# A change to a kernel

A Trainium2 kernel in raw Bass. Each change is traced through the code before it is run; then its result is given, and at the end why.

## The inputs

From the reference program:

~~~python
D_MODEL = 1024
BATCH = 1
SEQ = 128
DEPTH = 2
DEC_BATCH = 1
DEC_SEQ = 1024
PAST_LEN = 128
GRID_W = 64
N_BRANCH = 3
NA_HEADS = 8
NA_HEAD_DIM = 64
NA_WIDTH = NA_HEADS * NA_HEAD_DIM
NA_WIN_ROWS = 8
NA_WIN_COLS = 16
FNET_GROUPS = 4
FNET_GROUP_DIM = 128
FNET_WIDTH = FNET_GROUPS * FNET_GROUP_DIM
DIFF_HEADS = 4
DIFF_QK_DIM = 64
DIFF_V_DIM = 2 * DIFF_QK_DIM
DIFF_WIDTH = DIFF_HEADS * DIFF_V_DIM
BRANCH_WIDTH = 512
IN_WIDTH = 4 * NA_WIDTH + 2 * FNET_WIDTH + 4 * DIFF_WIDTH + N_BRANCH * D_MODEL
ROPE_BASE = 10000.0
EPS = 1e-6
Q_BLOCK = 128
NEG_INF = -1e30
kernel_name = "hybrid_diffusion_na_fnet_diffattn_step"
F32 = jnp.float32
_drawn_inputs = setup_inputs
def setup_inputs(seed: int = 0) -> dict:
    key = jax.random.key(seed)
    ks = jax.random.split(key, 24)
    n = jax.random.normal
    D = D_MODEL
    return {
        "x_prompt": n(ks[0], (BATCH, SEQ, D), F32),
        "x_sample": n(ks[1], (DEC_BATCH, DEC_SEQ, D), F32),
        "cache_na_k": n(ks[2], (DEC_BATCH, DEPTH, NA_HEADS, PAST_LEN, NA_HEAD_DIM), F32),
        "cache_na_v": n(ks[3], (DEC_BATCH, DEPTH, NA_HEADS, PAST_LEN, NA_HEAD_DIM), F32),
        "cache_diff_k": n(ks[4], (DEC_BATCH, DEPTH, DIFF_HEADS, PAST_LEN, 2 * DIFF_QK_DIM), F32),
        "cache_diff_v": n(ks[5], (DEC_BATCH, DEPTH, DIFF_HEADS, PAST_LEN, DIFF_V_DIM), F32),
        "c": n(ks[6], (DEC_BATCH, D), F32),
        "c_ctx": n(ks[7], (D,), F32),
        "norm_g": 1.0 + 0.02 * n(ks[8], (DEPTH, D), F32),
        "w_mod": 0.5 * D ** -0.5 * n(ks[9], (DEPTH, D, 3 * D), F32),
        "b_mod": 0.01 * n(ks[10], (DEPTH, 3 * D), F32),
        "w_in": D ** -0.5 * n(ks[11], (DEPTH, D, IN_WIDTH), F32),
        "na_rpb": 0.1 * n(ks[12], (DEPTH, NA_HEADS, 2 * NA_WIN_ROWS - 1, 2 * NA_WIN_COLS - 1), F32),
        "fnet_w": FNET_WIDTH ** -0.5 * n(ks[13], (DEPTH, FNET_WIDTH, FNET_WIDTH), F32),
        "diff_lq1": 0.1 * n(ks[14], (DEPTH, DIFF_QK_DIM), F32),
        "diff_lk1": 0.1 * n(ks[15], (DEPTH, DIFF_QK_DIM), F32),
        "diff_lq2": 0.1 * n(ks[16], (DEPTH, DIFF_QK_DIM), F32),
        "diff_lk2": 0.1 * n(ks[17], (DEPTH, DIFF_QK_DIM), F32),
        "diff_subln_g": 1.0 + 0.02 * n(ks[18], (DEPTH, DIFF_V_DIM), F32),
        "w_branch": BRANCH_WIDTH ** -0.5 * n(ks[19], (DEPTH, N_BRANCH, BRANCH_WIDTH, D), F32),
        "w_out": D ** -0.5 * n(ks[20], (DEPTH, D, D), F32),
        "final_g": 1.0 + 0.02 * n(ks[21], (D,), F32),
    }
def setup_inputs(seed=0):
    import zlib
    import numpy as np
    out = dict(_drawn_inputs(seed))
    spreads = {}
    factors = {'cache_na_k': 6.031,
     'cache_na_v': 5.075,
     'cache_diff_k': 4.796,
     'cache_diff_v': 4.496,
     'norm_g': 2.93,
     'b_mod': 4.14,
     'na_rpb': 39.32,
     'diff_lq1': 4.379,
     'diff_lk1': 5.297,
     'diff_lq2': 4.386,
     'diff_lk2': 6.101,
     'diff_subln_g': 8.0,
     'final_g': 7.519}
    for name, (base, spread) in spreads.items():
        noise = np.random.default_rng([zlib.crc32(name.encode()), seed]).standard_normal(out[name].shape)
        drawn = base * np.exp(spread * noise) if base else spread * noise
        out[name] = jnp.asarray(drawn.astype(out[name].dtype))
    for name, factor in factors.items():
        out[name] = (out[name] * factor).astype(out[name].dtype)
    return out
~~~

## The kernel

This version passes the check below. Parts that the changes do not touch are left out, as marked.

~~~python
import math
from collections import namedtuple
import numpy as np
import concourse.bass as bass
from concourse import mybir
F32 = mybir.dt.float32
F32R = mybir.dt.float32r
ALU = mybir.AluOpType
ACT = mybir.ActivationFunctionType
AX = mybir.AxisListType
P = 128
DEPTH = 2
D = 1024
KT = D // P
TL = 1024
TC = 128
T = TL + TC
TILES = T // P
LT = TL // P
CH = 384
NC = T // CH
PAST = 128
GW = 64
FIN_GROUPS = ((0, 2), (2, 6), (6, TILES))
WIN = 8
HEADS = 4
BW = 512
BK = BW // P
EPS = 1e-6
MODS = 3 * KT
# ... lines 31 to 33 left out
def fillers(l, ph, p):
    kinds = {"na": ("qkgvg", "qkgvg", "qkgvg", "ggggg"), "df": ("qgkgvg", "qkgvg", "qkgvg", "gggggg")}[ph][p]
    at = {"na": (0, 2, 4, 6), "df": (11, 14, 16, 18)}[ph][p]
    out = []
    for kind in kinds:
        if kind == "g":
            out.append(("g", l, "", at))
            at += 1
        else:
            out.append((kind, l, ph, p + 1))
    return out
def plan():
    out = []
# ... lines 47 to 54 stand in the diff
                out += [("z", l, ph, p)] + fillers(l, ph, p)
        out += [("b", l, "", i) for i in range(3 * KT)]
# ... lines 57 to 61 left out
CHUNK = {c: i for i, c in enumerate(STREAM)}
SPLIT = STREAM
# ... lines 64 to 69 stand in the diff
ZGATE_NO = {c: i for i, c in enumerate(c for c in UNIT_JOBS if c[0] == "z")}
def gate_no(c):
# ... lines 72 to 76 left out
        steps.append([units.pop(0) for _ in range(2 if t < more else 1)])
    return steps
GATES_NA = 11
# ... lines 80 to 85 left out
        steps.append([units.pop(0) for _ in range(2 if t in two else 1)])
# ... lines 87 to 89 left out
    for t, of in enumerate(df_steps(0, h)[1:]):
# ... lines 91 to 104 left out
    banks, before = {}, {}
    for l in range(DEPTH):
        for ph in ("na", "df"):
# ... lines 108 to 121 left out
BANK, BEFORE = unit_banks()
def chunk_k(c):
    return BK if c[0] in "wb" else KT
GH = TL // GW
# ... lines 126 to 137 left out
def build(nc, x_prompt, x_sample, cache_na_k, cache_na_v, cache_diff_k, cache_diff_v, cvec, norm_g, w_mod,
# ... lines 139 to 141 left out
    TB = T * 4
    TILE_B = P * 4
    class Place:
        def __init__(self, at):
            self.at = at
        def __call__(self, name, shape, dtype=F32):
            size = int(np.prod(shape[1:])) * 4
            t = nc.alloc_sbuf_tensor_at(name, shape, dtype, offset=self.at)
            self.at += (size + 31) // 32 * 32
            return t
    keep = Place(base)
    hhi = keep("hhi", [P, KT, T], F32R)
    hlo = keep("hlo", [P, KT, T], F32R)
# ... lines 155 to 172 left out
    y0 = keep.at
    arena0 = y0 + KT * TB
    TK = T + PAST
    pl = Place(arena0)
# ... lines 177 to 184 left out
    pl = Place(y0)
    xtok = pl("xtok", [P, TILES, D])
    wmod0 = nc.alloc_sbuf_tensor_at("wmod0", [P, 4, KT, MOD_GROUP * P], F32, offset=base)
    pl = Place(y0)
# ... lines 189 to 194 left out
    raw_at = pl.at
    qraw = pl("qraw", [P, T])
# ... lines 197 to 202 stand in the diff
    obuf = pl("obuf", [P, T])
# ... lines 204 to 209 stand in the diff
    mrow4 = pl("mrow4", [P, P])
    fold4 = pl("fold4", [P, 2])
# ... lines 212 to 214 left out
    assert pl.at <= nc.sbuf_usable_end, pl.at - nc.sbuf_usable_end
    pl = Place(na_at)
    zs2 = pl("zs2", [P, T])
    e1 = pl("e1", [P, 2, T])
# ... lines 219 to 251 stand in the diff
    oml = [branch_tiles("oml0", (y0 + TB, y0 + 3 * TB, base + 2 * TB, base + 3 * TB)),
           branch_tiles("oml1", [base + (8 + k) * TB for k in range(BK)]),
           branch_tiles("oml2", [y0 + (BK + k) * TB for k in range(BK)])]
    pl = Place(arena0 + KT * TB)
# ... lines 256 to 263 left out
    pl = Place(y0)
# ... lines 265 to 268 left out
    pl = Place(y0)
    lamraw = nc.alloc_sbuf_tensor_at("lamraw", [P, DEPTH, 4, 64], F32, offset=base + 4 * KT * MOD_GROUP * TILE_B)
    lammul = nc.alloc_sbuf_tensor_at("lammul", [P, DEPTH, 2, 64], F32, offset=base + 4 * KT * MOD_GROUP * TILE_B + DEPTH * 4 * 64 * 4)
    ps = nc.alloc_psum_tensor("ps", [P, 8, 512], F32)
    flat = ps[:].rearrange("p b n -> p (b n)")
    def group(g):
        return ps[:, 3 * g:3 * g + NC, 0:CH]
    def by_chunk(ap):
        return ap.rearrange("p (c n) -> p c n", n=CH)
    names = """bar setup_load m_load0 m_load1 m_load2 m_load3 mrow_done mrow_copied setup_done xtok_ready xtok_used w_load0 w_load1 w_hi w_lo w_used mod_used mod_ready
        sq_ready sq_added ss_done rstd_ready csil_ready cth_ready lprod_ready xtok_done t_ready hi_ready h_ready act_evac dve_evac th_ready bias_load mr_load mr_used mr_copied mr_done mr_added csilp_ready tab_load rope_load fg_load
        kc_load vc_load vc_hi vc_lo v_done v_hi v_lo x_hi x_split rope_done store k_store o_store g_store
        un_done u_evac z_tanh z_evac
        na_s na_b na_e na_p na_pt na_pth na_ptc na_pv na_o df_s df_m df_e df_p df_pt df_pth df_ptc df_pv df_o
        f_store u_pair pair_copied folded x_done q_done q_copied f_hi f_lo f_ctx
        sqo_ready sso_done sso_read rso_ready out_ready o_load0 o_load1 o_hi o_lo g_load0 g_load1 g_load2 y_added
        x_load0 x_load1 y_hi y_lo fin_tr fin_rs fin_y fin_st0 fin_st1""".split()
    S = namedtuple("Semaphores", names)(*[nc.alloc_semaphore(n) for n in names])
    w_load, o_load, x_load = (S.w_load0, S.w_load1), (S.o_load0, S.o_load1), (S.x_load0, S.x_load1)
    m_load = (S.m_load0, S.m_load1, S.m_load2, S.m_load3)
    g_load = (S.g_load0, S.g_load1, S.g_load2)
    barriers = {}
    def barrier(eng):
        barriers[eng] = barriers.get(eng, 0) + 1
        eng.drain().then_inc(S.bar, 1)
        eng.wait_ge(S.bar, 5 * barriers[eng])
    evacs = {"act": S.act_evac, "dve": S.dve_evac}
    def evacuated(*c):
        who = ROUTE[c[0]]
        return evacs[who], sum(ROUTE[x[0]] == who for x in JOBS[:JOB_NO[c] + 1])
# ... lines 299 to 302 left out
    def unit_evac(c, n):
        if c[0] == "z":
            return S.z_evac, NC * ZGATE_NO[c] + n + 1
        return S.u_evac, NC * PLAIN_NO[c] + n + 1
# ... lines 307 to 314 left out
    with nc.Block() as block:
        @block.sync
        def _(sp):
            issued = [0]
            mods = [0]
            def weights_to(n_end):
                while issued[0] < min(n_end, len(STREAM)):
# ... lines 322 to 325 left out
                    src = weight(*c).rearrange("(k p) n -> p k n", p=P)
# ... lines 327 to 342 left out
            def keep_streaming(c):
                weights_to(CHUNK[c] + 3)
                kind, l, ph, p = c
                if kind == "g":
                    sp.wait_ge(*unit_evac(c, NC - 1))
                    src = na_gates[p % 2] if p < GATES_NA else gst
                    sp.dma_start(gates_dram[p], src[:]).then_inc(S.g_store, 16)
                if kind in "kv":
                    out = {"na": (new_na_k, new_na_v), "df": (new_diff_k, new_diff_v)}[ph]["kv".index(kind)]
                    src = kraw[:, TL + PAST:] if kind == "k" else vT[:, TL:]
# ... lines 353 to 362 left out
            def cached(l, ph, p, n):
                ck, cv = {"na": (cache_na_k, cache_na_v), "df": (cache_diff_k, cache_diff_v)}[ph]
                if p:
                    sp.wait_ge(S.x_split, 2 * n)
                sp.dma_start(kraw[:, TL:TL + PAST], ck[l, p]).then_inc(S.kc_load, 16)
                if p:
                    sp.wait_ge(S.vc_lo, n)
                sp.dma_start(vraw[:], cv[l, p]).then_inc(S.vc_load, 16)
# ... lines 371 to 384 left out
            for l in range(DEPTH):
# ... lines 386 to 393 left out
                for p in range(HEADS):
                    n, u = 2 * HEADS * l + p, l * HEADS + p
                    weights_to(CHUNK["z", l, "na", p] + 3)
                    if p + 1 < HEADS:
                        cached(l, "na", p + 1, n + 1)
                        if p:
                            sp.wait_ge(S.na_b, u * 2 * TILES)
                        sp.dma_start(bias[:, (p + 1) % 2], rpb[l, p + 1]).then_inc(S.bias_load, 16)
                    for j, c in enumerate(fillers(l, "na", p)):
                        weights_to(CHUNK[c] + 3)
# ... lines 404 to 432 stand in the diff
                    weights_to(CHUNK["z", l, "df", h] + 3)
                    if h + 1 < HEADS:
                        cached(l, "df", h + 1, n0 + h + 1)
                    if h:
                        sp.wait_ge(S.out_ready, l * HEADS + h)
                        sp.dma_start(outs_dram[2, h - 1], obuf[:]).then_inc(S.o_store, 16)
                    if h == HEADS - 1:
                        sp.wait_ge(S.x_split, 2 * (n0 + HEADS))
                        sp.wait_ge(S.v_done, 3 * (n0 + HEADS))
                        sp.wait_ge(S.vc_lo, n0 + HEADS)
                        sp.wait_ge(S.k_store, 32 * (n0 + HEADS))
# ... lines 444 to 447 left out
                def gate_load(i):
# ... lines 449 to 451 left out
                    sp.dma_start(gth[:, i % 3, :], gates_dram[i]).then_inc(g_load[n % 3], 16)
                weights_to(CHUNK["b", l, "", 0] + 3)
                sp.wait_ge(S.df_pv, 5 * (l + 1) * HEADS)
                gate_load(0)
                gate_load(1)
                sp.wait_ge(S.sso_done, NC * (l + 1) * HEADS)
                out_load(BK)
                weights_to(CHUNK["b", l, "", 1] + 3)
                out_load(BK + 1)
                gate_load(2)
                for i in range(3 * KT):
                    weights_to(CHUNK["b", l, "", i] + 4)
                    if i == 2:
                        sp.wait_ge(S.out_ready, (l + 1) * HEADS)
                        sp.dma_start(outs_dram[2, HEADS - 1], obuf[:]).then_inc(S.o_store, 16)
                    if i < BK - 2:
                        out_load(BK + 2 + i)
                    if KT - 2 <= i < KT - 2 + BK:
                        sp.wait_ge(S.o_store, 16 * 2 * HEADS * (l + 1))
# ... lines 471 to 477 left out
                for m in range(KT):
                    weights_to(CHUNK["o", l, "", m] + 3)
                    if m >= 2:
                        sp.wait_ge(*evacuated("o", l, "", m - 2))
                        sp.dma_start(xold[:, m % 2, :], xs_dram[m]).then_inc(x_load[m % 2], 16)
                barrier(sp)
# ... lines 484 to 490 left out
        @block.tensor
# ... lines 492 to 509 stand in the diff
                    for step in between.get(k, ()):
                        step()
            def unit(c, n, k0=0, k1=KT):
                s, bank = SPLIT_NO[c], BANK[c, n]
                if k0 == 0:
                    if n == 0:
                        pe.wait_ge(S.w_lo, s + 1)
                    if BEFORE[c, n]:
                        pe.wait_ge(*unit_evac(*BEFORE[c, n]))
# ... lines 519 to 599 left out
            for l in range(DEPTH):
# ... lines 601 to 605 left out
                for p in range(HEADS):
# ... lines 607 to 652 left out
                    for t, units in enumerate(na_steps(l, p)):
# ... lines 654 to 664 left out
                            modulation_sums(MOD_STEPS * p + t)
# ... lines 666 to 714 stand in the diff
                    n, u = 2 * HEADS * l + HEADS + h, l * HEADS + h
                    n9, g0, o0 = u * TILES, u * (3 * LT + 1), u * 5
                    z, v = ("z", l, "df", h), ("v", l, "df", h)
# ... lines 718 to 803 left out
        def _(act):
            fn = nc.scalar.activation
            split = [0]
            def split_to(s_end):
                while split[0] < min(s_end, len(SPLIT)):
                    s = split[0]
                    n, kt = CHUNK[SPLIT[s]], chunk_k(SPLIT[s])
                    act.wait_ge(*loaded_no(n))
                    if s >= 2:
                        act.wait_ge(S.w_used, s - 1)
                    fn(whi[:, s % 2, 0:kt, :], wraw[:, n % 2, 0:kt, :], ACT.Copy).then_inc(S.w_hi, 1)
                    split[0] += 1
# ... lines 816 to 822 stand in the diff
                act.wait_ge(*unit_done(c, n))
                if kind == "z":
                    to = df_zs[p % 2] if ph == "df" else zs
                    fn(to[:, cols], src, ACT.Tanh, scale=0.5).then_inc(S.z_tanh, 1)
                elif kind == "g":
                    if n == 0:
                        at = gate_no(c)
                        if p >= GATES_NA:
                            act.wait_ge(S.g_store, 16 * at)
                        elif p >= 2:
                            act.wait_ge(S.g_store, 16 * (at - 1))
# ... lines 834 to 846 left out
            def raw_free(c, n):
                kind, l, ph, p = c
# ... lines 849 to 891 left out
            for l in range(DEPTH):
# ... lines 893 to 909 left out
                for p in range(HEADS):
# ... lines 911 to 938 left out
                    for t, units in enumerate(na_steps(l, p)):
# ... lines 940 to 944 left out
                        if l + 1 < DEPTH and t < MOD_STEPS:
                            act.wait_ge(S.mr_used, MOD_STEPS * p + t + 1)
                            fn(mrow4[:], ps[:, 5, 0:P], ACT.Copy).then_inc(S.mr_copied, 1)
# ... lines 948 to 950 left out
                            key_high(n + 1)
# ... lines 952 to 995 stand in the diff
                    fn(omh[i // BK][i % BK][:], branch_raw(i), ACT.Copy).then_inc(S.o_hi, 1)
# ... lines 997 to 999 left out
                def head_norm(u):
                    for c in range(NC):
                        act.wait_ge(S.sso_done, NC * u + c + 1)
                        fn(rso[:, c * CH:(c + 1) * CH], ps[:, 3 + c, 0:CH], ACT.Ln, bias=eps[:, 0:1],
# ... lines 1004 to 1010 stand in the diff
                act.wait_ge(S.rope_done, 2 * l * HEADS + 1)
                query_high()
                for i in range(NC):
# ... lines 1014 to 1016 left out
                for h in range(HEADS):
# ... lines 1018 to 1044 left out
                    value_high(n, 1, 2)
                    value_high(n, 2, 0)
# ... lines 1047 to 1052 stand in the diff
                    raw_free(*steps[0][0])
                    evacuate(*steps[0][0])
                    for t, units in enumerate(steps[1:]):
# ... lines 1056 to 1108 left out
        def _(dve):
# ... lines 1110 to 1137 left out
            for l in range(DEPTH):
# ... lines 1139 to 1175 left out
                def silu_unit(c, n):
                    _, _, ph, p = c
# ... lines 1178 to 1186 left out
                for p in range(HEADS):
# ... lines 1188 to 1190 left out
                    def biased(t, e):
                        nk, at = P * len(na_tiles(t)), bias_at(t)
# ... lines 1193 to 1232 left out
                    for t in range(TILES):
# ... lines 1234 to 1240 left out
                        if l + 1 < DEPTH and t < MOD_STEPS:
                            i = MOD_STEPS * p + t
                            dve.wait_ge(S.mr_done, i + 1)
# ... lines 1244 to 1285 stand in the diff
                                    omh[i // BK][i % BK][:].bitcast(F32), ALU.subtract).then_inc(S.o_lo, 1)
                def normed_head(u):
# ... lines 1288 to 1290 left out
                def gated_head(u):
                    dve.drain()
                    v.tensor_tensor(obuf[:], obuf[:], df_zs[u % 2][:], ALU.mult).then_inc(S.out_ready, 1)
                def rotated(x, part):
                    dve.drain()
# ... lines 1296 to 1308 left out
                for h in range(HEADS):
# ... lines 1310 to 1330 left out
                    def lows(t, g):
                        dve.wait_ge(S.df_pth, u * (3 * LT + 1) + 3 * t + g + 1)
                        w = min(4, TILES - 4 * g) if t < LT else 1
                        at = (slice(None), slice(4 * g, 4 * g + w), slice((t % 2) * P, (t % 2 + 1) * P))
# ... lines 1335 to 1383 left out
                for i in range(3 * KT):
                    b, m = divmod(i, KT)
                    n = l * 3 * KT + i
                    dve.wait_ge(g_load[n % 3], 16 * (n // 3 + 1))
                    dve.wait_ge(S.w_used, SPLIT_NO["b", l, "", i] + 1)
                    if i == 1:
                        dve.wait_ge(S.g_store, 16 * (l + 1) * 3 * KT)
                    if i == 3:
# ... lines 1392 to 1398 stand in the diff
                        v.tensor_tensor(ysum[:, m, :], ysum[:, m, :], out, ALU.add).then_inc(S.y_added, 1)
# ... lines 1400 to 1410 left out
                for m in range(KT):
# ... lines 1412 to 1418 stand in the diff
                        if lo == 0:
                            o, r = by_chunk(o), by_chunk(r)
                        x = v.scalar_tensor_tensor(out=o, in0=src, scalar=mul_g[:, m, j:j + 1], in1=r,
                                                   op0=ALU.mult, op1=ALU.add)
                    x.then_inc(S.dve_evac, 1)
                barrier(dve)
# ... lines 1425 to 1433 left out
        def _(pool):
            g_ = nc.gpsimd
            split = [0]
            def split_to(s_end):
                while split[0] < min(s_end, len(SPLIT)):
                    s = split[0]
                    n, kt = CHUNK[SPLIT[s]], chunk_k(SPLIT[s])
                    pool.wait_ge(S.w_hi, s + 1)
                    g_.tensor_tensor(wlo[:, s % 2, 0:kt, :], wraw[:, n % 2, 0:kt, :],
                                     whi[:, s % 2, 0:kt, :].bitcast(F32), ALU.subtract).then_inc(S.w_lo, 1)
                    split[0] += 1
# ... lines 1445 to 1459 left out
            for l in range(DEPTH):
# ... lines 1461 to 1466 left out
                def cached_low(n):
                    pool.wait_ge(S.vc_hi, n + 1)
                    g_.tensor_tensor(vlo[:, TILES, :], vraw[:], vhi[:, TILES, :].bitcast(F32), ALU.subtract
                                     ).then_inc(S.vc_lo, 1)
                n0 = 2 * HEADS * l
# ... lines 1472 to 1474 left out
                for p in range(HEADS):
# ... lines 1476 to 1478 left out
                    split_to(SPLIT_NO[cs[-1]] + 2)
                    if p + 1 < HEADS:
# ... lines 1481 to 1497 stand in the diff
                split_to(SPLIT_NO[fillers(l, "df", 0)[0]] + 1)
                key_low(n0)
# ... lines 1500 to 1538 left out
def window_tables(na_rpb):
# ... lines 1540 to 1542 left out
    for t in (0, 1, LT - 1):
# ... lines 1544 to 1548 left out
        at = slice(bias_at(t), bias_at(t) + len(tiles) * P)
# ... lines 1550 to 1559 left out
def kernel(x_prompt, x_sample, cache_na_k, cache_na_v, cache_diff_k, cache_diff_v, c, c_ctx, norm_g, w_mod, b_mod,
# ... lines 1561 to 1584 left out
    args = [nc.dram_tensor(n, a.shape, F32, kind="ExternalInput").ap() for n, a in ins.items()]
    args += [nc.dram_tensor(n, s, F32, kind="ExternalOutput").ap() for n, s in outs.items()]
    args.append(nc.dram_tensor("xs_dram", (KT, P, T), F32, kind="Internal").ap())
    args.append(nc.dram_tensor("outs_dram", (3, BK, P, T), F32, kind="Internal").ap())
    args.append(nc.dram_tensor("gates_dram", (3 * KT, P, T), F32, kind="Internal").ap())
# ... lines 1590 to 1595 left out
~~~

## The check

Each version is built for the chip and then run in the instruction-level simulator with its race detector on. The run must end, and the outputs must be finite and agree with the reference within bounds. A version can fail by a data race, a semaphore race, a deadlock, NaN or inf, wrong values, a read of memory that it has not written, or a refusal by the build. The simulator fills memory that was never written with NaN and refuses most reads of bytes that still belong to an earlier tile.

## Change 1, to the kernel above

~~~diff
--- before.py
+++ after.py
@@ -47,8 +47,7 @@
     for l in range(DEPTH):
         for ph in ("na", "fn", "df"):
             if ph == "fn":
-                out += [("u", l, ph, g) for g in range(HEADS)]
-                out += [(r, l, ph, m) for m in range(HEADS) for r in "zw"]
+                out += [(r, l, ph, m) for r in "uzw" for m in range(HEADS)]
                 continue
             out += [(r, l, ph, 0) for r in "qkv"]
             for p in range(HEADS):
@@ -64,6 +63,11 @@
 SPLIT_NO = {c: i for i, c in enumerate(SPLIT)}
 JOBS = [c for c in SPLIT if not in_units(c)]
 JOB_NO = {c: i for i, c in enumerate(JOBS)}
+FN_GROUP = {"u": (0, 1, 0, 0), "z": (0, 0, 0, 1), "w": (0, 1, 0, 1)}
+def bank_group(c):
+    return FN_GROUP[c[0]][c[3]] if c[0] in FN_GROUP else JOB_NO[c] % 2
+JOB_BEFORE = {c: next((x for x in JOBS[i - 1::-1] if bank_group(x) == bank_group(c)), None) if i else None
+              for i, c in enumerate(JOBS)}
 UNIT_JOBS = [c for c in SPLIT if in_units(c)]
 UNIT_NO = {c: i for i, c in enumerate(UNIT_JOBS)}
 PLAIN_NO = {c: i for i, c in enumerate(c for c in UNIT_JOBS if c[0] != "z")}
@@ -197,6 +201,7 @@
     kraw = pl("kraw", [P, TK])
     vT = pl("vT", [P, T])
     vraw = pl("vraw", [P, P])
+    gst_at = pl.at
     gst = pl("gst", [P, T])
     zs_at = pl.at
     zs = pl("zs", [P, T])
@@ -204,6 +209,7 @@
     stat = pl("stat", [P, 2, 8])
     na_at = pl.at
     gst2 = pl("gst2", [P, T])
+    bias_free = pl.at
     bias = pl("bias", [P, 2, 2, BIAS_W])
     mraw = pl("mraw", [P, KT, P])
     csilp = pl("csilp", [P, KT, 32])
@@ -219,33 +225,42 @@
     e2 = pl("e2", [P, T])
     aTh = pl("aTh", [P, LT + 1, 2 * P], F32R)
     aTl = pl("aTl", [P, LT + 1, 2 * P], F32R)
+    rope_at = pl.at
     cosT = pl("cosT", [P, TL])
     sinT = pl("sinT", [P, TL])
+    rope_end = pl.at
     xr = pl("xr", [P, T])
     xc = pl("xc", [P, TL])
     assert pl.at <= nc.sbuf_usable_end, pl.at - nc.sbuf_usable_end
     rso, sqo = xr, e2
     na_gates, df_zs = (gst, gst2), (zs, zs2)
     HK = TL // 4
-    pl = Place(y0)
+    raw = Place(raw_at)
+    tab_t = [raw(f"tab_t{j}", [P, 4, HK + 2]) for j in range(3)]
+    tab_c = raw("tab_c", [P, 2, P])
+    tab_x = raw("tab_x", [P, 2, P])
+    assert raw.at <= gst_at
+    pl = Place(bias_free)
+    tab_t.append(pl("tab_t3", [P, 4, HK + 2]))
     uT = pl("uT", [P, 2, T])
-    fth = pl("fth", [P, T])
-    fzs = pl("fzs", [P, T])
-    fout = pl("fout", [P, T])
-    tab_c = pl("tab_c", [P, 2, P])
-    tab_x = pl("tab_x", [P, 2, P])
-    tab_t = pl("tab_t", [P, 4, 4, HK + 2])
-    xcs = pl("xcs", [P, 4, 2, P])
+    fout = nc.alloc_sbuf_tensor_at("fout", [P, 2, T], F32, offset=pl.at - 2 * TB)
+    f_tiles = [y0 + k * TB for k in range(6)] + [pl.at, pl.at + TB]
+    xctx = nc.alloc_sbuf_tensor_at("xctx", [P, 2, P], F32, offset=y0 + 6 * TB)
+    pl.at += 2 * TB
+    ft = pl("ft", [P, T])
+    xcs = pl("xcs", [P, 2, 2, P])
+    qsb = pl("qsb", [P, 2, HK + 2])
+    assert pl.at <= rope_at
+    pl = Place(rope_end)
     xsum = pl("xsum", [P, 4, 2, P])
     xdif = pl("xdif", [P, 4, 2, P])
-    xctx = pl("xctx", [P, 2, P])
-    qsb = pl("qsb", [P, 2, HK + 2])
-    ft = pl("ft", [P, T])
-    fhi = pl("fhi", [P, HEADS, T], F32R)
-    flo = pl("flo", [P, HEADS, T], F32R)
     assert pl.at <= nc.sbuf_usable_end
+    pl = Place(gst_at)
+    fzs = [pl(f"fzs{m}", [P, T]) for m in range(HEADS)]
+    assert pl.at <= bias_free
     def branch_tiles(name, first):
         return [nc.alloc_sbuf_tensor_at(f"{name}{k}", [P, T], F32R, offset=a) for k, a in enumerate(first)]
+    fhi, flo = branch_tiles("fhi", f_tiles[:HEADS]), branch_tiles("flo", f_tiles[HEADS:])
     omh = [branch_tiles("omh0", (y0, y0 + 2 * TB, base, base + TB)),
            branch_tiles("omh1", [base + (4 + k) * TB for k in range(BK)]),
            branch_tiles("omh2", [y0 + k * TB for k in range(BK)])]
@@ -404,29 +419,32 @@
                         if l + 1 < DEPTH:
                             mod_to(MOD_STEPS * p + (3, 4, 6, 6, 6)[j])
                         keep_streaming(c)
+                        if p == HEADS - 1 and j == 0:
+                            sp.wait_ge(S.x_split, 2 * (n + 1))
+                            sp.wait_ge(S.v_done, 3 * (n + 1))
+                            sp.wait_ge(S.vc_lo, n + 1)
+                            sp.wait_ge(S.k_store, 32 * (n + 1))
+                            sp.wait_ge(S.na_b, u * 2 * TILES)
+                            sp.dma_start(tab_c[:], dft_c).then_inc(S.tab_load, 16)
+                            sp.dma_start(tab_x[:], dft_x).then_inc(S.tab_load, 16)
+                            for i in range(4):
+                                sp.dma_start(tab_t[i][:], dft_t[:, i]).then_inc(S.tab_load, 16)
                     sp.wait_ge(S.na_o, TILES * (u + 1))
                     sp.dma_start(outs_dram[0, p], obuf[:]).then_inc(S.o_store, 16)
-                sp.wait_ge(S.g_store, 16 * (l * 3 * KT + GATES_NA))
-                sp.wait_ge(S.k_store, 32 * (2 * HEADS * l + HEADS))
-                barrier(sp)
-                sp.wait_ge(S.o_store, 16 * (2 * HEADS * l + HEADS))
-                for out, src in ((tab_c[:], dft_c), (tab_x[:], dft_x), (tab_t[:], dft_t)):
-                    sp.dma_start(out, src).then_inc(S.tab_load, 16)
+                sp.wait_ge(*evacuated("u", l, "fn", 0))
+                sp.dma_start(cosT[:], rope[0]).then_inc(S.rope_load, 16)
+                sp.dma_start(sinT[:], rope[1]).then_inc(S.rope_load, 16)
+                n0 = 2 * HEADS * l + HEADS
                 for m in range(HEADS):
                     weights_to(CHUNK["w", l, "fn", m] + 4)
                     sp.wait_ge(*evacuated("w", l, "fn", m))
-                    sp.dma_start(outs_dram[1, m], fout[:]).then_inc(S.f_store, 16)
-                    if m == HEADS - 1:
-                        barrier(sp)
-                    sp.wait_ge(S.f_store, 16 * (l * HEADS + m + 1))
-                sp.dma_start(cosT[:], rope[0]).then_inc(S.rope_load, 16)
-                sp.dma_start(sinT[:], rope[1]).then_inc(S.rope_load, 16)
+                    sp.dma_start(outs_dram[1, m], fout[:, m % 2, :]).then_inc(S.f_store, 16)
+                    if m == 0:
+                        cached(l, "df", 0, n0)
                 def out_load(i):
                     if i >= BK + 2:
                         sp.wait_ge(S.o_lo, l * 3 * BK + i - 1)
                     sp.dma_start(branch_raw(i), outs_dram[i // BK, i % BK]).then_inc(o_load[i % 2], 16)
-                n0 = 2 * HEADS * l + HEADS
-                cached(l, "df", 0, n0)
                 for r in "qkv":
                     keep_streaming((r, l, "df", 0))
                 for h in range(HEADS):
@@ -492,18 +510,17 @@
         def _(pe):
             mm = nc.tensor.matmul
             def job(c, mhi, mlo, rows_ready=None, between={}):
-                s, j, kt = SPLIT_NO[c], JOB_NO[c], chunk_k(c)
-                mhi, mlo = ([x if c[0] == "b" else x[:, k, :] for k in range(kt) for x in (of[k] if c[0] == "b" else of,)]
-                            for of in (mhi, mlo))
+                s, at, kt = SPLIT_NO[c], 3 * bank_group(c), chunk_k(c)
+                mhi, mlo = ([of[k] if c[0] in "bw" else of[:, k, :] for k in range(kt)] for of in (mhi, mlo))
                 pe.wait_ge(S.w_lo, s + 1)
-                if j >= 2:
-                    pe.wait_ge(*evacuated(*JOBS[j - 2]))
+                if JOB_BEFORE[c]:
+                    pe.wait_ge(*evacuated(*JOB_BEFORE[c]))
                 for k in range(kt):
                     if rows_ready is not None:
                         pe.wait_ge(rows_ready[0], rows_ready[1] + k + 1)
                     for a, b in ((whi, mhi), (whi, mlo), (wlo, mhi)):
                         for n in range(NC):
-                            x = mm(ps[:, 3 * (j % 2) + n, 0:CH], a[:, s % 2, k, :], b[k][:, n * CH:(n + 1) * CH],
+                            x = mm(ps[:, at + n, 0:CH], a[:, s % 2, k, :], b[k][:, n * CH:(n + 1) * CH],
                                    start=(k == 0 and a is whi and b is mhi), stop=(k == kt - 1 and a is wlo))
                     if k == kt - 1:
                         x.then_inc(S.w_used, 1)
@@ -666,49 +683,70 @@
                         values(t)
                         if len(units) > 1:
                             unit(*units[1])
-                barrier(pe)
-                job(("u", l, "fn", 0), hhi, hlo)
-                pe.wait_ge(S.tab_load, 48 * (l + 1))
-                for g in range(HEADS):
+                def pair(g, j):
                     n = l * HEADS + g
-                    if g >= 1:
-                        pe.wait_ge(S.q_done, 2 * n)
-                        pe.wait_ge(S.f_ctx, n)
-                    if g + 1 < HEADS:
-                        job(("u", l, "fn", g + 1), hhi, hlo)
-                    pe.wait_ge(*evacuated("u", l, "fn", g))
-                    for j in range(5):
-                        if j >= 2:
-                            pe.wait_ge(S.folded, n * 5 + j - 1)
-                        for i, t in enumerate((j, j + 4) if j < 4 else (8,)):
-                            x = mm(ps[:, 6 + j % 2, 256 * i:256 * i + 256], uT[:, g % 2, t * P:(t + 1) * P],
-                                   tab_c[:].rearrange("p a b -> p (a b)"), start=True, stop=True)
-                        x.then_inc(S.u_pair, 1)
-                    pe.wait_ge(S.folded, n * 5 + 5)
-                    for i, bank in enumerate((3 * (g % 2), 3 * (g % 2) + 1, 3 * (g % 2) + 2, 6)):
+                    if j < 2 and g:
+                        pe.wait_ge(*((S.q_done, 2 * n), (S.f_ctx, n))[j])
+                    if j >= 2:
+                        pe.wait_ge(S.folded, n * 5 + j - 1)
+                    for i, t in enumerate((j, j + 4) if j < 4 else (8,)):
+                        x = mm(ps[:, 6 + j % 2, 256 * i:256 * i + 256], uT[:, g % 2, t * P:(t + 1) * P],
+                               tab_c[:].rearrange("p a b -> p (a b)"), start=True, stop=True)
+                    x.then_inc(S.u_pair, 1)
+                def over_channels(g):
+                    return {j + 2: (lambda j=j: pair(g, j),) for j in range(5)}
+                def over_tokens(g):
+                    n = l * HEADS + g
+                    pe.wait_ge(S.folded, n * 5 + 4)
+                    for i, bank in enumerate((3, 4, 5, 6)):
+                        if bank == 6:
+                            pe.wait_ge(S.folded, n * 5 + 5)
                         x_in, part = ((xsum, 0), (xsum, 1), (xdif, 0), (xdif, 1))[i]
                         width = (HK + 1) if i < 2 else HK
                         for j in range(4):
-                            x = mm(ps[:, bank, 0:width], x_in[:, j, part, :], tab_t[:, j, i, 0:width],
+                            x = mm(ps[:, bank, 0:width], x_in[:, j, part, :], tab_t[j][:, i, 0:width],
                                    start=(j == 0), stop=(j == 3))
                         x.then_inc(S.x_done, 1)
                     for i in range(2):
                         x = mm(ps[:, 7, 0:P], xctx[:, i, :], tab_x[:, i, :], start=(i == 0), stop=(i == 1))
                     x.then_inc(S.x_done, 1)
+                pe.wait_ge(*unit_evac(fillers(l, "na", HEADS - 1)[-1], NC - 1))
+                job(("u", l, "fn", 0), hhi, hlo)
+                pe.wait_ge(S.na_o, TILES * HEADS * (l + 1))
+                if l + 1 < DEPTH:
+                    pe.wait_ge(S.mr_added, MODS)
+                pe.wait_ge(S.tab_load, 96 * (l + 1))
+                pe.wait_ge(*evacuated("u", l, "fn", 0))
+                job(("u", l, "fn", 1), hhi, hlo, None, over_channels(0))
+                job(("u", l, "fn", 2), hhi, hlo)
+                pe.wait_ge(*evacuated("u", l, "fn", 1))
+                over_tokens(0)
+                job(("u", l, "fn", 3), hhi, hlo, None, over_channels(1))
+                pe.wait_ge(S.q_done, 2 * (l * HEADS + 1))
+                over_tokens(1)
+                pe.wait_ge(*evacuated("u", l, "fn", 2))
+                job(("z", l, "fn", 0), hhi, hlo, None, over_channels(2))
+                pe.wait_ge(S.q_done, 2 * (l * HEADS + 2))
+                over_tokens(2)
+                pe.wait_ge(*evacuated("u", l, "fn", 3))
+                job(("z", l, "fn", 1), hhi, hlo, None, over_channels(3))
+                pe.wait_ge(S.q_done, 2 * (l * HEADS + 3))
+                over_tokens(3)
+                job(("z", l, "fn", 2), hhi, hlo)
                 pe.wait_ge(S.q_done, 2 * (l + 1) * HEADS)
+                job(("z", l, "fn", 3), hhi, hlo)
                 pe.wait_ge(S.f_ctx, (l + 1) * HEADS)
+                pe.wait_ge(S.f_lo, (l + 1) * HEADS)
                 for m in range(HEADS):
-                    job(("z", l, "fn", m), hhi, hlo)
-                    if m == 0:
-                        pe.wait_ge(S.f_lo, (l + 1) * HEADS)
                     job(("w", l, "fn", m), fhi, flo)
-                barrier(pe)
                 def square_sums(u):
                     pe.wait_ge(S.sqo_ready, u + 1)
                     for c in range(NC):
                         mm(ps[:, 3 + c, 0:CH], ones[:], sqo[:, c * CH:(c + 1) * CH], start=True, stop=True
                            ).then_inc(S.sso_done, 1)
                 for r in "qkv":
+                    if r in "qk":
+                        pe.wait_ge(*evacuated("w", l, "fn", HEADS - 2 + "qk".index(r)))
                     for i in range(NC):
                         unit((r, l, "df", 0), i)
                 for h in range(HEADS):
@@ -816,7 +854,7 @@
             def projected(*c):
                 split_to(SPLIT_NO[c] + 2)
                 act.wait_ge(S.w_used, SPLIT_NO[c] + 1)
-                return group(JOB_NO[c] % 2)
+                return group(bank_group(c))
             def evacuate(c, n):
                 kind, l, ph, p = c
                 src, cols = ps[:, BANK[c, n], 0:CH], slice(n * CH, (n + 1) * CH)
@@ -952,44 +990,58 @@
                         for c, i in units:
                             raw_free(c, i)
                             evacuate(c, i)
-                barrier(act)
-                for g in range(HEADS):
+                def forward(g):
+                    u_in = projected("u", l, "fn", g)
+                    grid = uT[:, g % 2, 0:TL].rearrange("p (r c) -> p c r", c=GW)
+                    for i, (a, b) in enumerate(((0, 24), (24, 48), (48, GW))):
+                        fn(grid[:, a:b], u_in[:, i, 0:(b - a) * GH].rearrange("p (c r) -> p c r", r=GH), ACT.Copy)
+                    fn(uT[:, g % 2, TL:], u_in[:, 2, TL - 2 * CH:], ACT.Copy).then_inc(S.act_evac, 1)
+                def pair_copies(g, under):
+                    split_to(SPLIT_NO[under] + 2)
+                    for j in range(4):
+                        act.wait_ge(S.u_pair, 5 * (l * HEADS + g) + j + 1)
+                        fn(xcs[:, j % 2].rearrange("p a b -> p (a b)"), ps[:, 6 + j % 2, 0:256], ACT.Copy
+                           ).then_inc(S.pair_copied, 1)
+                def over_tokens(g):
                     n = l * HEADS + g
-                    if g == 0:
-                        act.wait_ge(S.o_store, 16 * (2 * HEADS * l + HEADS))
-                        act.wait_ge(S.k_store, 32 * (2 * HEADS * l + HEADS))
-                    for gg in ((0, 1) if g == 0 else (g + 1,) if g + 1 < HEADS else ()):
-                        u_in = projected("u", l, "fn", gg)
-                        grid = uT[:, gg % 2, 0:TL].rearrange("p (r c) -> p c r", c=GW)
-                        for i, (a, b) in enumerate(((0, 24), (24, 48), (48, GW))):
-                            fn(grid[:, a:b], u_in[:, i, 0:(b - a) * GH].rearrange("p (c r) -> p c r", r=GH), ACT.Copy)
-                        fn(uT[:, gg % 2, TL:], u_in[:, 2, TL - 2 * CH:], ACT.Copy).then_inc(S.act_evac, 1)
-                    for j in range(4):
-                        act.wait_ge(S.u_pair, 5 * n + j + 1)
-                        fn(xcs[:, j].rearrange("p a b -> p (a b)"), ps[:, 6 + j % 2, 0:256], ACT.Copy
-                           ).then_inc(S.pair_copied, 1)
                     for i in range(2):
                         act.wait_ge(S.x_done, 5 * n + 2 * i + 2)
                         w = (HK + 1) if i == 0 else HK
                         if g:
                             act.wait_ge(S.q_done, 2 * (n - 1) + i + 1)
-                        fn(qsb[:, i, 0:w], ps[:, 3 * (g % 2) + 1 if i == 0 else 6, 0:w], ACT.Copy).then_inc(S.q_copied, 1)
+                        fn(qsb[:, i, 0:w], ps[:, 4 if i == 0 else 6, 0:w], ACT.Copy).then_inc(S.q_copied, 1)
                     act.wait_ge(S.x_done, 5 * n + 5)
                     if g:
                         act.wait_ge(S.f_lo, n)
                     fn(ft[:, TL:], ps[:, 7, 0:P], ACT.Copy).then_inc(S.f_ctx, 1)
                     act.drain()
                     act.wait_ge(S.q_done, 2 * n + 2)
-                    fn(fhi[:, g, TL:], ft[:, TL:], ACT.Copy)
-                    fn(fhi[:, g, 0:TL].rearrange("p (c r) -> p c r", r=GH), ft[:, 0:TL].rearrange("p (r c) -> p c r", c=GW),
+                    fn(fhi[g][:, TL:], ft[:, TL:], ACT.Copy)
+                    fn(fhi[g][:, 0:TL].rearrange("p (c r) -> p c r", r=GH), ft[:, 0:TL].rearrange("p (r c) -> p c r", c=GW),
                        ACT.Copy).then_inc(S.f_hi, 1)
-                for m in range(HEADS):
+                def fn_gate(m):
                     g = projected("z", l, "fn", m)
-                    if m:
-                        act.wait_ge(*evacuated("w", l, "fn", m - 1))
-                    fn(by_chunk(fth[:]), g, ACT.Tanh, scale=0.5).then_inc(S.th_ready, 1)
-                    split_to(SPLIT_NO["w", l, "fn", m] + 3)
-                barrier(act)
+                    if m == 0:
+                        act.wait_ge(S.o_store, 16 * (2 * HEADS * l + HEADS))
+                        act.wait_ge(S.g_store, 16 * (l * 3 * KT + GATES_NA))
+                    fn(by_chunk(fzs[m][:]), g, ACT.Tanh, scale=0.5).then_inc(S.th_ready, 1)
+                forward(0)
+                pair_copies(0, ("u", l, "fn", 1))
+                forward(1)
+                forward(2)
+                over_tokens(0)
+                pair_copies(1, ("u", l, "fn", 3))
+                forward(3)
+                over_tokens(1)
+                pair_copies(2, ("z", l, "fn", 0))
+                fn_gate(0)
+                over_tokens(2)
+                pair_copies(3, ("z", l, "fn", 1))
+                fn_gate(1)
+                over_tokens(3)
+                fn_gate(2)
+                fn_gate(3)
+                split_to(SPLIT_NO["w", l, "fn", HEADS - 1] + 3)
                 def out_high(i):
                     n = l * 3 * BK + i
                     act.wait_ge(o_load[i % 2], 16 * (n // 2 + 1))
@@ -1004,7 +1056,6 @@
                            scale=1.0 / P).then_inc(S.sso_read, 1)
                     act.drain()
                     fn(rso[:], rso[:], ACT.Exp, scale=-0.5).then_inc(S.rso_ready, 1)
-                act.wait_ge(S.f_store, 16 * (l + 1) * HEADS)
                 for r in "qk":
                     for i in range(NC):
                         evacuate((r, l, "df", 0), i)
@@ -1047,6 +1098,8 @@
                     if h:
                         head_norm(u - 1)
                     evacuate(z, 1)
+                    if h == 0:
+                        act.wait_ge(S.f_store, 16 * (l + 1) * HEADS)
                     exps(0, 0)
                     exps(0, 1)
                     evacuate(z, 2)
@@ -1244,42 +1297,47 @@
                             v.tensor_scalar(modr[:, i, :], ps[:, 5, P:P + 2], bcol[:, l + 1, i:i + 1], None, ALU.add
                                             ).then_inc(S.mr_added, 1)
                         gated(t)
-                barrier(dve)
-                for g in range(HEADS):
+                def folds(g):
                     n = l * HEADS + g
-                    for j in range(5):
-                        if j < 4:
-                            dve.wait_ge(S.pair_copied, 4 * n + j + 1)
-                            hi = ps[:, 6 + j % 2, 256:512]
-                            lo = xcs[:, j].rearrange("p a b -> p (a b)")
-                            v.tensor_tensor(xsum[:, j].rearrange("p a b -> p (a b)"), lo, hi, ALU.add)
-                            v.tensor_tensor(xdif[:, j].rearrange("p a b -> p (a b)"), lo, hi, ALU.subtract
-                                            ).then_inc(S.folded, 1)
-                        else:
-                            dve.wait_ge(S.u_pair, 5 * n + 5)
-                            v.tensor_copy(xctx[:].rearrange("p a b -> p (a b)"), ps[:, 6, 0:256]).then_inc(S.folded, 1)
+                    for j in range(4):
+                        dve.wait_ge(S.pair_copied, 4 * n + j + 1)
+                        hi = ps[:, 6 + j % 2, 256:512]
+                        lo = xcs[:, j % 2].rearrange("p a b -> p (a b)")
+                        v.tensor_tensor(xsum[:, j].rearrange("p a b -> p (a b)"), lo, hi, ALU.add)
+                        v.tensor_tensor(xdif[:, j].rearrange("p a b -> p (a b)"), lo, hi, ALU.subtract
+                                        ).then_inc(S.folded, 1)
+                    dve.wait_ge(S.u_pair, 5 * n + 5)
+                    v.tensor_copy(xctx[:].rearrange("p a b -> p (a b)"), ps[:, 6, 0:256]).then_inc(S.folded, 1)
+                def over_tokens(g):
+                    n = l * HEADS + g
                     if g:
                         dve.wait_ge(S.f_lo, n)
                     for i in range(2):
-                        bank = 3 * (g % 2) + 2 * i
+                        bank = 3 + 2 * i
                         first = 1 if i == 0 else 0
                         w = (HK + 1) if i == 0 else HK
                         dve.wait_ge(S.q_copied, 2 * n + i + 1)
                         v.tensor_tensor(ft[:, i:i + 2 * w - 1:2], ps[:, bank, 0:w], qsb[:, i, 0:w], ALU.subtract)
                         v.tensor_tensor(ft[:, TL - 2 * first - i:TL // 2:-2], ps[:, bank, first:HK],
                                         qsb[:, i, first:HK], ALU.add).then_inc(S.q_done, 1)
+                def fn_gate(m):
+                    dve.wait_ge(S.th_ready, l * HEADS + m + 1)
+                    v.scalar_tensor_tensor(out=by_chunk(fzs[m][:]), in0=by_chunk(fzs[m][:]), scalar=1.0,
+                                           in1=group(bank_group(("z", l, "fn", m))), op0=ALU.add, op1=ALU.mult
+                                           ).then_inc(S.dve_evac, 1)
+                for g in range(HEADS):
+                    folds(g)
+                    if g >= 2:
+                        fn_gate(g - 2)
+                    over_tokens(g)
+                fn_gate(2)
+                fn_gate(3)
                 for m in range(HEADS):
-                    dve.wait_ge(S.th_ready, l * HEADS + m + 1)
-                    v.scalar_tensor_tensor(out=by_chunk(fzs[:]), in0=by_chunk(fth[:]), scalar=1.0,
-                                           in1=group(JOB_NO["z", l, "fn", m] % 2), op0=ALU.add, op1=ALU.mult
-                                           ).then_inc(S.dve_evac, 1)
-                    dve.drain()
                     dve.wait_ge(S.w_used, SPLIT_NO["w", l, "fn", m] + 1)
-                    if m:
-                        dve.wait_ge(S.f_store, 16 * (l * HEADS + m))
-                    v.tensor_tensor(by_chunk(fout[:]), group(JOB_NO["w", l, "fn", m] % 2), by_chunk(fzs[:]), ALU.mult
-                                    ).then_inc(S.dve_evac, 1)
-                barrier(dve)
+                    if m >= 2:
+                        dve.wait_ge(S.f_store, 16 * (l * HEADS + m - 1))
+                    v.tensor_tensor(by_chunk(fout[:, m % 2, :]), group(bank_group(("w", l, "fn", m))),
+                                    by_chunk(fzs[m][:]), ALU.mult).then_inc(S.dve_evac, 1)
                 def out_low(i):
                     dve.wait_ge(S.o_hi, l * 3 * BK + i + 1)
                     v.tensor_tensor(oml[i // BK][i % BK][:], branch_raw(i),
@@ -1392,7 +1450,7 @@
                         dve.wait_ge(S.o_store, 16 * 2 * HEADS * (l + 1))
                     out = ysum[:, m, :] if b == 0 else gth[:, i % 3, :]
                     v.scalar_tensor_tensor(out=by_chunk(out), in0=by_chunk(gth[:, i % 3, :]), scalar=1.0,
-                                           in1=group(JOB_NO["b", l, "", i] % 2), op0=ALU.add, op1=ALU.mult
+                                           in1=group(bank_group(("b", l, "", i))), op0=ALU.add, op1=ALU.mult
                                            ).then_inc(S.dve_evac, 1)
                     if b:
                         dve.drain()
@@ -1412,7 +1470,7 @@
                     n = l * KT + m
                     dve.wait_ge(S.w_used, SPLIT_NO["o", l, "", m] + 1)
                     dve.wait_ge(x_load[m % 2], 16 * (n // 2 + 1))
-                    g = group(JOB_NO["o", l, "", m] % 2)
+                    g = group(bank_group(("o", l, "", m)))
                     for src, lo, hi, j in ((g[:, 0:2], 0, 2 * CH, 0), (g[:, 2, 0:TL - 2 * CH], 2 * CH, TL, 0),
                                            (g[:, 2, TL - 2 * CH:], TL, T, 1)):
                         o, r = xT[:, m, lo:hi], xold[:, m % 2, lo:hi]
@@ -1481,17 +1539,15 @@
                         query_low(n + 1)
                         key_low(n + 1)
                     split_to(SPLIT_NO[cs[-1]] + 3)
-                barrier(pool)
                 for p in range(HEADS):
-                    split_to(SPLIT_NO["u", l, "fn", 0] + min(p, 2) + 3)
+                    split_to(SPLIT_NO["z", l, "fn", p] + 1)
                     pool.wait_ge(S.f_hi, l * HEADS + p + 1)
-                    g_.tensor_tensor(flo[:, p, TL:], ft[:, TL:], fhi[:, p, TL:].bitcast(F32), ALU.subtract)
-                    g_.tensor_tensor(flo[:, p, 0:TL].rearrange("p (c r) -> p c r", r=GH),
+                    g_.tensor_tensor(flo[p][:, TL:], ft[:, TL:], fhi[p][:, TL:].bitcast(F32), ALU.subtract)
+                    g_.tensor_tensor(flo[p][:, 0:TL].rearrange("p (c r) -> p c r", r=GH),
                                      ft[:, 0:TL].rearrange("p (r c) -> p c r", c=GW),
-                                     fhi[:, p, 0:TL].bitcast(F32).rearrange("p (c r) -> p c r", r=GH), ALU.subtract
+                                     fhi[p][:, 0:TL].bitcast(F32).rearrange("p (c r) -> p c r", r=GH), ALU.subtract
                                      ).then_inc(S.f_lo, 1)
                 split_to(SPLIT_NO["w", l, "fn", HEADS - 1] + 3)
-                barrier(pool)
                 n0 = 2 * HEADS * l + HEADS
                 split_to(SPLIT_NO["z", l, "df", 0] + 1)
                 query_low(n0)
~~~

### Trace

1. Hunks in order.
- `plan`: fn chunks become u0-3, z0-3, w0-3.
- `FN_GROUP`, `bank_group`, `JOB_BEFORE`: the PSUM group of each job and its predecessor in that group.
- `gst_at`, `bias_free`: address marks.
- Layout: `tab_t[0..2]`, `tab_c`, `tab_x` over qraw..vraw; `tab_t3`, `uT`/`fout`, two flo tiles, `ft`, `xcs`, `qsb` from `bias_free`; `xsum`, `xdif` over `xr`/`xc`; `fzs0-3` from `gst_at`; fhi and flo0-1 at `y0`.
- sp: tables load in the last na head (6 DMAs); rope loads earlier; two barriers and the `f_store` waits go; `cached(l,"df",0)` moves.
- pe, act, dve, pool: fn phase interleaved, both barriers removed; `xcs` has 2 slots, `fout` 2 slots.

2. `bank_group` tests `c[0] in FN_GROUP`, so na and df "z" chunks would map too, but `JOBS` holds only non-unit chunks. `over_tokens` uses banks 3-6 and 7; banks 3-5 are group 1. u1 is group 1; pe waits `evacuated(u1)` before `over_tokens(0)`. z3 is group 1 and follows `q_done` ≥ 2(l+1)HEADS; `q_done` follows `q_copied`, so banks 3, 4, 5 are read. Order holds.

3. Tables. Six DMAs give 96 per layer; pe waits `96 * (l + 1)`, the full count. `tab_t3` is 4·258·4 = 4128 bytes over `bias` slot 0. With p = 3, l = 0, u = 3, sp waits `na_b` ≥ 54, all bias reads of heads 0..2. Head 3 reads slot 1. Whether 4128 bytes stay inside slot 0 depends on `BIAS_W`, whose line is left out. The raw region is 4608+5120+4608+512 = 14848 bytes; the tables need 3·4128+2048 = 14432. The assert holds.

4. `fzs` spans 4·4608 = 18432 bytes from `gst_at`; gst, zs, obuf, stat (64), gst2 give 18496. The assert holds. `fzs0` = gst, `fzs1` = zs, `fzs2` = obuf, `fzs3` = stat plus most of gst2. `fn_gate(0)` waits `o_store` ≥ 64 and `g_store` ≥ 176 at l = 0, both full counts.

5. `uT` over the old na tiles. act's `forward(0)` writes `uT[:, 0]` after `w_used` of u0 only. pe issues u0 after the last filler's `unit_evac`, before its `na_o` wait. Does dve still read bias slot 1 then? pe's earlier PV matmuls depend on the `biased` chain, and the Trainium skill, TensorE: Matmul & The Clock Gate, states matmuls complete in program order. The deciding lines are left out; `mraw`/`csilp` overlap likewise cannot be located.

6. Rope load. `cosT`/`sinT` alias na-phase bytes above `na_at`; sp waits `evacuated(u0)`. Offset of `rope_at` from `na_at`: 4608+9216+4608+9216+9216 = 36864. What na tile lies there depends on `BIAS_W`, not printed. In layer 1 the layer-0 readers of `cosT` and `sinT` finished before the layer-0 end barrier.

7. Pair loop, g = 0. `pair(0,0)` writes bank 6 after `na_o`; `pair(0,2)` waits `folded` ≥ 1 before reusing bank 6. act's copy into `xcs[:, 0]` at j = 2 waits `u_pair` ≥ 3, which follows `folded` ≥ 1, carried by the xdif instruction that reads `lo` last. act reads bank 6 columns 0:256, dve reads 256:512 after `pair_copied`: sequential. j = 4 writes bank 6 after `folded` ≥ 3, and act's j = 2 read precedes that. Closed by `pe.wait_ge(S.folded, n * 5 + j - 1)`.

8. g = 1. `forward(2)` overwrites `uT[:, 0]` after `w_used` of u2, issued after all `pair(0, j)`. `pair(1,0)` waits `q_done` ≥ 2 (bank 6 copied), `pair(1,1)` waits `f_ctx` ≥ 1 (bank 7 copied). dve's `folds(1)` overwrites `xsum` after `pair_copied` ≥ 5, downstream of pe's `over_tokens(0)`. `xctx` rewrite follows `u_pair` ≥ 10. `ft` rewrite: dve waits `f_lo` ≥ n.

9. Deadlock test on the weight splits. act: `pair_copies(0, u1)` splits up to u2, which needs `w_used` of u0: met. `forward(1)` needs no new split. `forward(2)` splits u3, needing u1 done. `pair_copies(1, u3)` splits z0, needing u2 done. pool, p = 0: `split_to(z0 + 1)` needs `w_hi` of z0 before computing `flo[0]`; act issues that split after `over_tokens(0)`, before it waits `f_lo` ≥ 1 in `over_tokens(1)`. p = 1: z1 is split in `pair_copies(2, z0)`, needing u3 done; then `f_lo` 2 for `over_tokens(2)`. p = 2: z2 is split in `pair_copies(3, z1)`; `fn_gate(0)` splits to z0+2, already done. p = 3: z3 is split in `fn_gate(2)`, needing z1 done. Then `fn_gate(2)` waits z2. `f_lo` 3 is needed by act's `over_tokens(3)`, and needs only the z2 split. No cycle. sp's `weights_to(w0 + 4)` depends on `w_lo` progress through unseen lines, in stream order.

10. Evacuation counts. dve's order of `dve_evac` is z0, z1, z2, z3, w0..w3, equal to `JOBS`. `JOB_BEFORE`: z1→z0, z2→z1, z3→u1, w0→z2, w1→z3, w2→w0. dve's `fn_gate(0)` sits between `folds(2)` and `over_tokens(2)`; job z1 waits for it. `folds(3)` needs pairs inside z1, then `fn_gate(1)`. Consistent.

11. `fout` aliases `uT`; w0's evacuation follows every pair matmul. dve reads `fzs[m]` after its own in-place `fn_gate(m)` write, with the old `dve.drain()` removed. The read waits `w_used` of w(m); pe's job w0 waited `evacuated(z2)`, w1 waited `evacuated(z3)`. The counter covers z0..z2 for m = 0 and z3 from m = 1. The read-after-write is ordered through pe.

12. `f_store` counts. Before: sp ran `sp.wait_ge(S.f_store, 16 * (l * HEADS + m + 1))` after each store, so one store was in flight. That line is removed. Now sp issues store 0 after `evacuated(w0)` and store 1 after `evacuated(w1)`, both `.then_inc(S.f_store, 16)`. Does anything hold store 1 until store 0 completes? Between them stand `cached(l,"df",0)` with p = 0, which has no waits, `weights_to`, whose semaphores concern weight slots, and `evacuated(w1)`. dve's evacuation of w1 has no `f_store` wait, since m = 1 < 2. So stores 0 and 1 can be in flight together.

13. The consumer. At l = 0, m = 2, dve runs `dve.wait_ge(S.f_store, 16 * (0 + 2 - 1))` = 16, meaning "store 0 has read `fout[:, 0]`". The Trainium skill, DMA: Bandwidth & Descriptors, states that each engine adds its own +1 and that two DMAs in flight on one semaphore can fill a wait for 16 with mixed completions. The value 16 can be reached by store 0, store 1 or a mix. At m = 3 the wait is 32; store 2 is issued after w2's evacuation and is unordered with store 1, so 32 is ambiguous as well. The overwrite of `fout[:, 0]` then lacks a certain order after store 0, but the wait itself comes first. act's wait for 64 is a full count and sound.

14. Later places. `cached(df,0)` overwrites `kraw`/`vraw` (tables) after `evacuated(w0)`, past all table reads. df units wait `evacuated(w2)` for q and `evacuated(w3)` for k. act's q evacuation writes qraw, which does not alias `fout`; the `f_store` wait moved before `exps`, which write `e1` over `fout`. `zs2` (df_zs[1]) lies at `na_at`, used later than w3.

15. Weighing. The unseen aliasing of steps 5 and 6 could give a data race earlier, but nothing printed shows it. Steps 12 and 13 show, on every schedule structure, a wait on `f_store` for 16 that two unordered DMAs can meet, reached in layer 0 at m = 2. The forecast is a semaphore race there; a data race on `fout` is the second candidate.

Verdict before the run: it fails with a semaphore race (chance of passing: 12 in 100).

### Result

The version failed with a semaphore race.

~~~text
SemaphoreRace: DVE (I-25852) waits for semaphore $178 f_store >= 16, which can be met by SP (I-400) (incremented it to 16) and also by SP (I-406) (incremented it to 32): on hardware the wait may pass after either.
~~~

## Trying a fix

Steps 12 and 13 found this: DVE's `f_store` >= 16 is its `m` = 2 wait, I-400 is store 0, I-406 store 1. Each store needs its predecessor's completion before issue; one SP wait supplies that, keeps both `fout` slots, and also covers `m` = 3.

~~~diff
--- before.py
+++ after.py
@@ -439,4 +439,6 @@
                     weights_to(CHUNK["w", l, "fn", m] + 4)
                     sp.wait_ge(*evacuated("w", l, "fn", m))
+                    if m:
+                        sp.wait_ge(S.f_store, 16 * (l * HEADS + m))
                     sp.dma_start(outs_dram[1, m], fout[:, m % 2, :]).then_inc(S.f_store, 16)
                     if m == 0:
~~~

Store 1 now issues after the count of 16 and store 2 after 32, so each count has one meaning for DVE. Layer 1 starts after layer 0's full count. The waits depend only on stores already issued, so they add no deadlock cycle, and no space or total changes. The remaining risk is a fault hidden by the first: the aliases of steps 5 and 6 rest on left-out lines. Passing is still the likelier outcome. Chance of passing: 77 in 100.

The patched version passed the check.

The run confirms that with the added wait no race or deadlock remains in the check; it was not run on a chip. I-400 and I-406 are stores 0 and 1: store 2 waits for w2's evacuation, which follows DVE's wait for 16, so only those two can bring `f_store` to 16 and 32 before it. The patch cures the fault but adds more order than needed: stores 0 and 1 use different `fout` slots, yet may no longer be in flight together. It is also not true that each store needs its predecessor's completion before issue: store 3 is issued after w3's evacuation, so its increments already come after both of DVE's waits in that layer, and it needs no added wait. A store can still run beside the next evacuation.

## Why change 1 failed

The rule is in the Trainium skill, DMA: Bandwidth & Descriptors: each engine adds its own 1 as it finishes, so a wait that leaves out a DMA in flight on the same semaphore can be met before the DMAs that it counts have finished. Before the change, SP's wait after each store kept one in flight. Eight engines finishing both stores give 16 while the others may still read `fout[:, 0]`, so a chip could store overwritten data (not run).

The trace in hindsight. Steps 12 and 13 decided it and hold. Steps 3, 5 and 6 rested on the unprinted `BIAS_W` and left-out reader lines, step 9 on the unseen waits in `weights_to`, and step 14 on the unseen destination of the q evacuation. The patched version differs from the failing one only by an SP wait before stores 1 to 3 of a layer, so it keeps the layout and the split order, and its pass reports no fault at those places. The added wait comes after the table load, the `uT` writes and the rope load of layer 0. It could hide a missing order only in code that follows it. The ambiguous wait for 32 at m = 3 follows from the code, but no message reports it.

To carry over. When a change removes a wait between DMAs that share a semaphore, check every wait on that semaphore for a DMA that it does not count and that can be in flight. Such a DMA is safe if it is ordered after the wait, or after the completion of the DMAs that the wait counts. Otherwise add one of those orders or give the slots their own semaphores, and check the waits on each again.
